# A change to a kernel

A Trainium2 kernel in Tile for eight cores. Each change is traced through the code before it is run; then its result is given, and at the end why.

## The inputs

From the reference program:

~~~python
D_MODEL = 1024
BATCH = 1
SEQ = 256
DEPTH = 2
GRID_W = 64
N_MIXERS = 2
NORM_EPS = 1e-6
ROPE_THETA = 10000.0
RET_HEADS = 4
RET_DK = 256
RET_DV = 512
RET_QK = RET_HEADS * RET_DK
RET_V = RET_HEADS * RET_DV
RET_CHUNK = 128
ATT_HEADS = 8
ATT_KV_HEADS = 2
ATT_HD = 128
ATT_GROUP = ATT_HEADS // ATT_KV_HEADS
ATT_Q = ATT_HEADS * ATT_HD
ATT_KV = ATT_KV_HEADS * ATT_HD
Q_BLOCK = 128
D_FF = 2816
N_EXPERTS = 8
TOP_K = 2
D_FF_EXPERT = 3584
kernel_name = 'hybrid_retention_gqa_moe_adaln_encoder'
_drawn_inputs = setup_float32
def setup_float32(seed: int = 0) -> dict:
    key = jax.random.key(0)
    ks = iter(jax.random.split(key, 40))
    D = D_MODEL
    def nrm(shape, scale):
        return jax.random.normal(next(ks), shape, jnp.float32) * scale
    def gain(n):
        return 1.0 + nrm((n,), 0.02)
    a = 5.0 + jnp.arange(RET_HEADS, dtype=jnp.float32)
    base_logit = jnp.log(2.0 ** a - 1.0)
    inp = {}
    inp['x'] = nrm((BATCH, SEQ, D), 1.0)
    inp['c'] = nrm((BATCH, D), 1.0)
    inp['l0_ada_w'] = nrm((D, 6 * D), 0.5 * D ** -0.5)
    inp['l0_ada_b'] = nrm((6 * D,), 0.01)
    inp['l0_norm1_g'] = gain(D)
    inp['l0_norm2_g'] = gain(D)
    inp['l0_ret_w_in'] = nrm((D, 2 * RET_QK + 2 * RET_V), D ** -0.5)
    inp['l0_ret_decay_logit'] = base_logit[None, :] + nrm((2, RET_HEADS), 0.01)
    inp['l0_ret_gn_g'] = gain(RET_V)
    inp['l0_ret_w_out'] = nrm((RET_V, D), RET_V ** -0.5)
    inp['l0_ffn_w_gate'] = nrm((D, D_FF), D ** -0.5)
    inp['l0_ffn_w_up'] = nrm((D, D_FF), D ** -0.5)
    inp['l0_ffn_w_down'] = nrm((D_FF, D), D_FF ** -0.5)
    inp['l1_ada_w'] = nrm((D, 6 * D), 0.5 * D ** -0.5)
    inp['l1_ada_b'] = nrm((6 * D,), 0.01)
    inp['l1_norm1_g'] = gain(D)
    inp['l1_norm2_g'] = gain(D)
    inp['l1_attn_w_qkv'] = nrm((D, ATT_Q + 2 * ATT_KV), D ** -0.5)
    inp['l1_attn_q_norm_g'] = gain(ATT_HD)
    inp['l1_attn_k_norm_g'] = gain(ATT_HD)
    inp['l1_attn_w_out'] = nrm((ATT_Q, D), ATT_Q ** -0.5)
    inp['l1_moe_w_router'] = nrm((D, N_EXPERTS), D ** -0.5)
    inp['l1_moe_b_router'] = nrm((N_EXPERTS,), 0.01)
    inp['l1_moe_w_gate'] = nrm((N_EXPERTS, D, D_FF_EXPERT), D ** -0.5)
    inp['l1_moe_w_up'] = nrm((N_EXPERTS, D, D_FF_EXPERT), D ** -0.5)
    inp['l1_moe_w_down'] = nrm((N_EXPERTS, D_FF_EXPERT, D), D_FF_EXPERT ** -0.5)
    inp['final_ada_w'] = nrm((D, 2 * D), 0.5 * D ** -0.5)
    inp['final_ada_b'] = nrm((2 * D,), 0.01)
    inp['final_norm_g'] = gain(D)
    return inp
def setup_float32(seed=0):
    import zlib
    import numpy as np
    out = dict(_drawn_inputs(seed))
    spreads = {}
    factors = {'l0_ada_b': 3.97,
     'l0_norm1_g': 5.802,
     'l0_norm2_g': 5.995,
     'l0_ret_gn_g': 6.686,
     'l1_ada_b': 4.733,
     'l1_norm1_g': 8.0,
     'l1_norm2_g': 18.632,
     'l1_attn_q_norm_g': 8.0,
     'l1_attn_k_norm_g': 8.0,
     'l1_moe_b_router': 29.209,
     'final_ada_b': 4.39,
     'final_norm_g': 7.756}
    for name, (base, spread) in spreads.items():
        noise = np.random.default_rng([zlib.crc32(name.encode()), seed]).standard_normal(out[name].shape)
        drawn = base * np.exp(spread * noise) if base else spread * noise
        out[name] = jnp.asarray(drawn.astype(out[name].dtype))
    for name, factor in factors.items():
        out[name] = (out[name] * factor).astype(out[name].dtype)
    return out
def setup_inputs():
    return {k: jnp.asarray(v).astype(jnp.bfloat16) for k, v in setup_float32(0).items()}
~~~

## The kernel

This version passes the check below. Parts that the changes do not touch are left out, as marked.

~~~python
import ml_dtypes
import numpy as np
from concourse import bass, mybir
BF = mybir.dt.bfloat16
F32 = mybir.dt.float32
F16 = mybir.dt.float16
I32 = mybir.dt.int32
ACT = mybir.ActivationFunctionType
ALU = mybir.AluOpType
AX = mybir.AxisListType
ENG = mybir.EngineType
EPS = 1e-6
ALL8 = ("core_a", "core_b", "hbm")
QUAD = ("core_a", "core_b")
def input_shard_spec():
    return {
        "l0_ada_w": (None, ALL8),
        "l0_ada_b": (ALL8,),
        "l1_ada_w": (None, ALL8),
        "l1_ada_b": (ALL8,),
        "final_ada_w": (None, ALL8),
        "final_ada_b": (ALL8,),
# ... lines 23 to 32 left out
def _tables():
    seq = 256
    row = np.repeat(np.arange(4, dtype=np.float32), 64)
    col = np.tile(np.arange(64, dtype=np.float32), 4)
    def axial(dim):
        half = dim // 2
        q = half // 2
        fr = 10000.0 ** (-np.arange(0, q, dtype=np.float32) * 2.0 / half)
        c, s = [], []
        for pos in (row, col):
            ang = pos[:, None] * fr[None, :]
            c += [np.cos(ang), np.cos(ang)]
            s += [-np.sin(ang), np.sin(ang)]
        return np.concatenate(c, 1), np.concatenate(s, 1)
    def tm(a):
        return a.reshape(2, 128, -1).transpose(1, 0, 2).reshape(128, -1)
    cr, sr = axial(256)
# ... lines 50 to 54 left out
    mb = (i < j).astype(np.float32) / 16.0
    ident = np.eye(128, dtype=np.float32)
    tri = (np.arange(128)[:, None] < np.arange(128)[None, :]).astype(np.float32)
    c0 = np.concatenate([ident, tri], 1)
    c1 = np.concatenate([tm(cr), tm(sr), tm(absd), tm(mf), tm(mb)], 1)
    ca32 = np.concatenate([tm(ca), tm(sa)], 1).astype(np.float32)
    iota = np.tile(np.arange(1, 257, dtype=np.float16)[None, :], (128, 1))
    bf = ml_dtypes.bfloat16
    return c0.astype(bf), c1.astype(np.float16), ca32, iota
def kernel(tc, ins, outs):
    nc = tc.nc
    out = outs[0]
    V, S, P, G, D = nc.vector, nc.scalar, nc.tensor, nc.gpsimd, nc.sync
# ... lines 68 to 70 left out
    ca_d = nc.inline_tensor(ca_np, name="catab")
    io_d = nc.inline_tensor(iota_np, name="iotatab")
    SLOT = 14336
    NSLOT = 7
    with tc.sbuf_pool(name="main", bufs=1) as pool:
        cur = [0]
        def at(off, shape, dt, name):
            return pool.tile(shape, dt, name=name, tag=name, offset=off)
        def size(shape, dt):
            n = int(np.prod(shape[1:])) * {BF: 2, F16: 2, F32: 4, I32: 4}[dt]
            return (n + 31) // 32 * 32
        class Region:
            def __init__(self, lo, hi):
                self.lo = self.p = lo
                self.hi = hi
            def t(self, shape, dt, name):
                o = self.p
                self.p += size(shape, dt)
                assert self.p <= self.hi, (name, self.p, self.hi)
                return at(o, shape, dt, name)
            def sub(self, n):
                o = self.p
                self.p += n
                assert self.p <= self.hi, (self.p, self.hi)
                return Region(o, o + n)
        root = Region(0, 207 * 1024)
        per = root.sub(17664)
        rem = root.sub(34 * 1024)
        tmpA = root.sub(17920)
        wdnr = root.sub(6144)
        ring = root.sub(SLOT * NSLOT)
        c0 = per.t([128, 256], BF, "c0")
        ident = c0[:, 0:128]
        tri = c0[:, 128:256]
        ident16 = per.t([128, 128], F16, "ident16")
        onesm = per.t([128, 128], BF, "onesm")
        ones1 = per.t([128, 128], BF, "ones1")
        iota = per.t([128, 256], F16, "iota")
        catab = per.t([128, 2, 2, 128], F32, "catab")
# ... lines 110 to 113 left out
        pay1 = per.t([128, 8], F32, "pay1")
        flat1 = per.t([128, 64], F32, "flat1")
        vrow = per.t([64, 128], BF, "vrow")
        vrow0 = per.t([16, 128], BF, "vrow0")
# ... lines 118 to 129 left out
        shfB = per.t([128, 1024], F32, "shfB")
# ... lines 131 to 135 left out
        grow = per.t([128, 4, 128], F32, "grow")
        r16 = per.t([128, 2], F32, "r16")
        x3t = per.t([128, 2, 128], F32, "x3t")
        bgu = per.t([128, 6], F32, "bgu")
        epsr = per.t([128, 1], F32, "epsr")
        wzero = per.t([128, 512], BF, "wzero")
        stz = per.t([128, 16], F32, "stz")
        m0AG = rem.t([128, 8, 6], F32, "m0AG")
        m1AG = rem.t([128, 8, 8], F32, "m1AG")
        gnAG = rem.t([128, 8, 16], F32, "gnAG")
        xx_lo = rem.p
        x1AG = rem.t([128, 8, 256], F16, "x1AG")
        x2AG = rem.t([128, 8, 256], F16, "x2AG")
        oAG = rem.t([128, 8, 256], F16, "oAG")
        x3AG = rem.t([128, 8, 156], F32, "x3AG")
        rxM = rem.t([128, 8, 256], BF, "rxM")
        uAG = rem.t([128, 8, 132], F32, "uAG")
        z1AG = rem.t([128, 8, 256], F16, "z1AG")
        f1AG = rem.t([128, 8, 256], F16, "f1AG")
        slot = [Region(ring.lo + i * SLOT, ring.lo + (i + 1) * SLOT) for i in range(NSLOT)]
        order = [2, 5, 6, 0, 3, 4, 1]
        mid = Region(slot[3].lo, slot[4].hi)
        last = Region(slot[5].lo, slot[6].hi)
        shared = [m0AG, m1AG, gnAG, z1AG, x1AG, f1AG, x2AG, oAG, x3AG, rxM, uAG]
        sp = D.partition_id()
        dvp = V.partition_id()
        acp = S.partition_id()
        gate = [None]
        def load(out, in_, **kw):
            d = D.dma_start(out=out, in_=in_, **kw)
            if gate[0] is not None:
                tc.add_manual_dep(d.ins, gate[0].ins.name, mybir.DependencyInfo(mybir.DependencyClass.Sync, mybir.DependencyReason.DATA), reason="gate")
                gate[0] = None
        def act_table(n):
            S.add_instruction(mybir.InstLoadActFuncSet(name=nc.get_next_instruction_name(), act_func_set_id=n, ins=[], outs=[]))
        xin = tmpA.t([128, 2, 1024], BF, "xin")
# ... lines 172 to 185 left out
        wdn = at(wdnr.lo, [128, 3, 1024], BF, "wdn")
        def col(ap, lo, n):
            return ap[:, bass.ds(lo, n)].rearrange("(k p) c -> p k c", p=128)
        man = tc.manual_schedule(engines={ENG.SP, ENG.PE, ENG.DVE, ENG.Activation, ENG.Pool})
        man.__enter__()
        act_table(6)
        S.dma_start(out=cT[:], in_=ins["c"].rearrange("o (p k) -> p (o k)", p=128))
        vlist = {"l0_norm2_g": (0, 8), "l1_norm1_g": (8, 8), "l1_norm2_g": (16, 8), "final_norm_g": (24, 8), "l1_ada_b": (32, 6), "final_ada_b": (38, 2), "l0_ret_gn_g": (40, 2)}
        def vload(q, n):
            o, c = vlist[n]
            q.dma_start(out=vrow[o:o + c], in_=ins[n].rearrange("(i p) -> i p", p=128))
        S.dma_start(out=c0[:], in_=c0_d[:, :])
        S.dma_start(out=vrow0[0:8], in_=ins["l0_norm1_g"].rearrange("(i p) -> i p", p=128))
        S.dma_start(out=vrow0[8:14], in_=ins["l0_ada_b"].rearrange("(i p) -> i p", p=128))
# ... lines 200 to 205 left out
        def load_win(i):
            load(win[:, :, i * 256:(i + 1) * 256], col(ins["l0_ret_w_in"], wbase[i], 256))
# ... lines 208 to 217 left out
        with tc.collective(replica_groups=[list(range(8))], shared_outs=[t[:] for t in shared], sems=len(shared)) as cc:
            sem_of = {id(t): cc.sems[i] for i, t in enumerate(shared)}
            def gather(dst, src):
                s = sem_of[id(dst)]
                inc = cc.remote_dma_broadcast_einops(dst[:], src, remote_sem=s, repeat="R p f -> S p R f")
                cc.wait_inc(s, inc, acquire=[dst[:]])
            def alltoall(dst, src):
                s = sem_of[id(dst)]
                inc = cc.remote_dma_broadcast_einops(dst[:], src, remote_sem=s, rearrange="R p S f -> S p R f")
                cc.wait_inc(s, inc, acquire=[dst[:]])
            def rsq(dst, src, scale=None):
                S.activation(out=dst, in_=src, func=ACT.Ln, scale=1.0 if scale is None else scale, bias=epsr[0:dst.shape[0], :])
                S.activation(out=dst, in_=dst, func=ACT.Exp, scale=-0.5)
            def sigm(t):
                S.activation(out=t, in_=t, func=ACT.Exp, scale=-1.0)
                S.activation(out=t, in_=t, func=ACT.Ln, bias=1.0)
                S.activation(out=t, in_=t, func=ACT.Exp, scale=-1.0)
            wt = {}
            todo = [(i, k) for i in range(12) for k in range(0, 8, 2)]
            def moe_load(n):
                for i, k in todo[:n]:
                    e, m = divmod(i, 3)
                    if (e, m) not in wt:
                        wt[e, m] = at(slot[order[i % NSLOT]].lo, [128, 8, 896] if m < 2 else [128, 7, 1024], BF, f"w{i}")
                    src = ins[("l1_moe_w_gate", "l1_moe_w_up", "l1_moe_w_down")[m]][e].rearrange("(k p) c -> p k c", p=128)
                    hi = min(k + 2, 8 if m < 2 else 7)
                    load(wt[e, m][:, k:hi], src[:, k:hi])
                del todo[:n]
            with tc.psum_pool(name="psA", bufs=8) as ps, tc.sbuf_pool(name="small", bufs=2) as sm:
                def pt(shape, dt=F32, name="ps"):
                    return ps.tile(shape, dt, name=name, tag="ps")
                def warm(n):
                    pw_ = pt([128, 512], name="pwarm")
                    for _ in range(n):
                        P.matmul(pw_[:], lhsT=wzero[:, 0:128], rhs=wzero[:], start=True, stop=True)
                ssx = sm.tile([128, 2], F32, name="ssx")
                rsx = sm.tile([128, 2], F32, name="rsx")
# ... lines 255 to 274 left out
                def matvec(dst, w, bias, n):
                    pm = pt([128, 8], name="pm")
                    for i in range(n):
                        for k in range(8):
                            P.matmul(pm[:, i:i + 1], lhsT=w[:, k, i * 128:(i + 1) * 128], rhs=cA[:, k:k + 1], start=k == 0, stop=k == 7)
                    return V.tensor_tensor(out=dst, in0=pm[:, 0:n], in1=bias, op=ALU.add)
# ... lines 281 to 298 left out
                DT = sm.tile([128, 512], F32, name="DT", bufs=1)
                DB = sm.tile([128, 512], F32, name="DB", bufs=1, tag="DB")
# ... lines 301 to 315 left out
                def vmm(dst, c, t):
                    for k in range(8):
                        P.matmul(dst[:, t], lhsT=hT[:, k, t * 128:(t + 1) * 128], rhs=win[:, k, c:c + 256], start=k == 0, stop=k == 7)
# ... lines 319 to 323 left out
                vsb = sm.tile([128, 2, 256], F16, name="vsb", tag="gt")
                for t in range(2):
                    t1 = sm.tile([128, 2, 256], F32, name="t1", bufs=1, tag="t1")
                    t2 = sm.tile([128, 2, 256], F32, name="t2", bufs=1, tag="t2")
                    qr = sm.tile([128, 2, 256], F16, name="qr")
# ... lines 329 to 343 left out
                sd = sm.tile([128, 2, 256], F16, name="sd", tag="ut")
# ... lines 345 to 363 left out
                xg_ = sm.tile([128, 2, 256], F32, name="xg_", bufs=1, tag="t1")
                V.tensor_scalar(out=xg_[:], in0=pg[:], scalar1=-80.0, scalar2=None, op0=ALU.max)
                sg = sm.tile([128, 2, 256], F32, name="sg", bufs=1)
# ... lines 367 to 375 left out
                gpair = sm.tile([128, 2, 16], F32, name="gpair", bufs=1)
                V.tensor_copy(gpair[:], gnAG[:, bass.ds((dvp // 2) * 2, 2), :])
                mv = sm.tile([128, 2, 2], F32, name="mv", bufs=1)
                rgn = sm.tile([128, 2], F32, name="rgn", bufs=1)
                nmr = sm.tile([128, 1], F32, name="nmr", bufs=1)
                zt = sm.tile([128, 2, 256], F16, name="zt", tag="qk")
                yn = sm.tile([128, 2, 256], F32, name="yn", bufs=1, tag="t2")
                gst = sm.tile([128, 2, 2, 6], F32, name="gst", bufs=1)
# ... lines 384 to 392 left out
                zT = [sm.tile([128, 256], F16, name=f"zT{c}", tag="av", bufs=3) for c in range(2)]
# ... lines 394 to 401 left out
                def spread(dst, pieces, buf):
                    for i, p_ in enumerate(pieces):
                        S.copy(out=buf[:, 2 * i], in_=p_[:, 0])
                        last_ = V.tensor_copy(buf[:, 2 * i + 1], p_[:, 1])
                    alltoall(dst, buf[:])
                    gate[0] = last_
                def collect(src):
                    p_ = pt([128, 256], name="pc")
                    for r in range(8):
                        P.matmul(p_[:], lhsT=ident16[:], rhs=src[:, r], start=r == 0, stop=r == 7)
                    return p_
# ... lines 413 to 440 left out
                def resid(dst, src, gate_, pm):
                    last_inst[0] = V.scalar_tensor_tensor(out=dst, in0=pm, scalar=gate_, in1=src, op0=ALU.mult, op1=ALU.add)
                last_inst = [None]
                pc = collect(z1AG)
                xb = sm.tile([128, 256], F16, name="xb")
# ... lines 446 to 460 left out
                def squares(src, dst):
                    for k4 in range(4):
                        if k4 % 2 == 0:
                            S.activation(out=dst[:, 2 * k4:2 * k4 + 2], in_=src[:, 2 * k4:2 * k4 + 2], func=ACT.Square)
                        else:
                            V.tensor_tensor(out=dst[:, 2 * k4:2 * k4 + 2], in0=src[:, 2 * k4:2 * k4 + 2], in1=src[:, 2 * k4:2 * k4 + 2], op=ALU.mult)
                sq = at(tmpA.lo, [128, 8, 256], BF, "sq")
                squares(x1AG, sq)
                rb = sm.tile([128, 256], F32, name="rb", bufs=1)
# ... lines 470 to 484 left out
                for c, (a, b) in enumerate(fch):
                    w = b - a
                    gu = sm.tile([128, 2, 256], F32, name="gu", tag="gu")
                    eg = sm.tile([128, 256], F32, name="eg")
                    av = sm.tile([128, 256], F16, name="av", bufs=3)
# ... lines 490 to 510 left out
                bq = sm.tile([128, 256], F32, name="bq", bufs=1, tag="sg")
# ... lines 512 to 517 left out
                bv = sm.tile([128, 1], F32, name="bv", bufs=1)
# ... lines 519 to 523 left out
                gC = sm.tile([128, 2, 2, 128], F32, name="gC", bufs=1, tag="t1")
                gS = sm.tile([128, 2, 2, 128], F32, name="gS", bufs=1, tag="t2")
                def half(ap, r):
                    return ap.rearrange("p a (h r f) -> p a h r f", h=2, r=2)[:, :, :, r]
                for t in range(2):
                    G.tensor_tensor(out=gC[:, t], in0=qg[:], in1=catab[:, 0, t].unsqueeze(1).broadcast_to([128, 2, 128]), op=ALU.mult)
                    for pr in range(2):
                        G.tensor_tensor(out=half(gS[:, t], pr), in0=half(qg[:], 1 - pr), in1=catab[:, 1, t].rearrange("p (h r f) -> p h r f", h=2, r=2)[:, :, pr].unsqueeze(1).broadcast_to([128, 2, 2, 32]), op=ALU.mult)
                warm(2)
                pc2 = collect(f1AG)
                xb2 = sm.tile([128, 256], F16, name="xb")
                resid(xb2[:], x1T[:], mods0[:, 5:6], pc2[:])
# ... lines 536 to 540 left out
                load(brow[:], ins["l1_moe_b_router"][:].partition_broadcast(128))
                moe_load(7)
                resid(x2T[:], x1T[:], mods0[:, 5:6], pc2[:])
                warm(6)
                isc = float(128 ** -0.5)
                sq2 = at(tmpA.lo, [128, 8, 256], BF, "sq2")
                squares(x2AG, sq2)
                pq = []
                pr_ = pt([128, 2], name="pr_")
                for t in range(2):
                    p_ = pt([128, 384], name="pq")
                    for k in range(8):
                        P.matmul(p_[:], lhsT=x2AG[:, k, t * 128:(t + 1) * 128], rhs=wqs[:, k], start=k == 0, stop=k == 7)
                    pq.append(p_)
                    if t == 0:
                        for t_ in range(2):
                            for k in range(8):
                                P.matmul(pr_[:, t_:t_ + 1], lhsT=sq2[:, k, t_ * 128:(t_ + 1) * 128], rhs=onesm[:, 0:1], start=k == 0, stop=k == 7)
                r2 = sm.tile([128, 2], F32, name="r2", bufs=1)
                rsq(r2[:], pr_[:])
                qTk = sm.tile([128, 2, 256], F16, name="qTk", tag="qr")
                vt = sm.tile([128, 2, 128], F16, name="vt", bufs=1)
                rq = sm.tile([128, 2, 2], F32, name="rq", bufs=1)
                ssq = sm.tile([128, 2, 2], F32, name="ssq", bufs=1)
                qn = [sm.tile([128, 2, 128], F16, name="qn") for _ in range(2)]
                scq = sm.tile([128, 128], F32, name="scq", bufs=1)
                qks, u1s, u2s = [], [], []
                for t in range(2):
                    qk = sm.tile([128, 2, 128], F32, name="qk")
                    V.scalar_tensor_tensor(out=qk[:].rearrange("p a d -> p (a d)"), in0=pq[t][:, 0:256], scalar=r2[:, t:t + 1], in1=bq[:], op0=ALU.mult, op1=ALU.add)
                    qks.append(qk)
                for t in range(2):
# ... lines 573 to 576 left out
                    u1 = sm.tile([128, 2, 128], F32, name="u1", tag="gt")
                    u2 = sm.tile([128, 2, 128], F32, name="u2", tag="ut")
# ... lines 579 to 588 left out
                rqs = sm.tile([128, 2], F32, name="rqs", bufs=1)
                V.tensor_scalar(out=rqs[:], in0=rq[:, :, 0], scalar1=isc, scalar2=None, op0=ALU.mult)
                pTs = sm.tile([128, 2, 256], F16, name="pTs", tag="qr")
                ppt = [pt([128, 256], F16, name="ppt") for _ in range(2)]
                mx = sm.tile([128, 2], F32, name="mx", bufs=1)
                sme = sm.tile([128, 2], F32, name="sme", bufs=1)
# ... lines 595 to 600 left out
                for it in range(2):
                    V.reduce_max(out=mx[:, it:it + 1], in_=pss_[it][:], axis=AX.X)
                    V.scalar_tensor_tensor(out=mx[:, it:it + 1], in0=mx[:, it:it + 1], scalar=-1.0, in1=rqs[:, it:it + 1], op0=ALU.mult, op1=ALU.mult)
                    pe_ = sm.tile([128, 256], F32, name="pe_", tag="gt")
# ... lines 605 to 608 left out
                for it in range(2):
                    V.reciprocal(out=sme[:, it:it + 1], in_=sme[:, it:it + 1])
                    pn = sm.tile([128, 256], F16, name="pn")
# ... lines 612 to 619 left out
                ob = sm.tile([128, 256], F16, name="ob", bufs=1)
# ... lines 621 to 625 left out
                x3p = sm.tile([128, 156], F32, name="x3p", bufs=1)
# ... lines 627 to 631 left out
                for i, c in enumerate((mods1[:, 2:3], mods1[:, 5:6], own5[:, 4:5], own5[:, 3:4])):
                    dg = sm.tile([128, 128], F16, name="dg")
# ... lines 634 to 639 left out
                x2t = sm.tile([128, 2, 128], F32, name="x2t", bufs=1)
# ... lines 641 to 649 left out
                xb3 = sm.tile([128, 256], F16, name="xb")
# ... lines 651 to 653 left out
                for t in range(2):
                    P.matmul(plg[:, t], lhsT=xb3[:, t * 128:(t + 1) * 128], rhs=wrs[:], start=True, stop=True)
                V.tensor_tensor(out=x3t[:], in0=x3t[:], in1=x2t[:], op=ALU.add)
                sq3 = sm.tile([128, 128], F32, name="sq3", tag="pe_")
                for t in range(2):
                    S.activation(out=sq3[:], in_=x3t[:, t], func=ACT.Square, accum_out=x3p[:, 152 + t:153 + t])
                V.tensor_tensor(out=x3p[:, 0:128].bitcast(F16).rearrange("p (t d) -> p t d", t=2), in0=x3t[:], in1=grow[:, 3:4].broadcast_to([128, 2, 128]), op=ALU.mult)
                gate[0] = V.tensor_copy(x3p[:, 128:144], plg[:].rearrange("p t e -> p (t e)"))
                gather(x3AG, x3p[:])
                for h2 in range(2):
                    psf = pt([128, 512], name="psf")
                    for k4 in range(4):
                        k = h2 * 4 + k4
                        dg = sm.tile([128, 128], F16, name="dg")
                        V.tensor_scalar(out=dg[:], in0=ident16[:], scalar1=flat1[:, 48 + k:49 + k], scalar2=None, op0=ALU.mult)
                        P.matmul(psf[:, k4 * 128:(k4 + 1) * 128], lhsT=ones1[:], rhs=dg[:], start=True, stop=True)
                    S.copy(out=shfB[:, h2 * 512:(h2 + 1) * 512], in_=psf[:])
            tmpB = Region(tmpA.lo, tmpA.hi)
            PT = [tmpB.t([128, 2, 256], BF, f"PT{e}") for e in range(4)]
            x3r = at(xx_lo, [128, 2, 8, 128], F16, "x3r")
            Q = tmpB.t([128, 4, 2, 256], F16, "Q")
            moo = tmpB.t([128, 8, 2, 128], BF, "moo")
            ys3 = tmpB.t([128, 2, 1024], BF, "ys3")
            moe_load(len(todo))
            with tc.psum_pool(name="psB", bufs=1) as pp, tc.sbuf_pool(name="moe", bufs=2) as ms:
                wa = [pp.tile([128, 512], F32, name=f"wa{i}") for i in range(4)]
                wb = [pp.tile([128, 512], F32, name=f"wb{i}") for i in range(4)]
                for i, t in enumerate(wa):
                    if i % 2:
                        S.activation(out=t[:], in_=wzero[:], func=ACT.Copy)
                    else:
                        V.memset(t[:], 0.0)
                def small(shape, name, dt=F32):
                    return ms.tile(shape, dt, name=name, bufs=1)
                for t in wb:
                    V.memset(t[:], 0.0)
                own = bass.ds((dvp % 2) * 4, 4)
                red = small([128, 26], "red")
                V.reduce_sum(out=red[:], in_=x3AG[:, :, 128:154].rearrange("p r c -> p c r"), axis=AX.X)
                r3 = small([128, 2], "r3")
                rsq(r3[:], red[:, 24:26], 1.0 / 1024.0)
                V.tensor_scalar(out=r16[:], in0=r3[:], scalar1=16.0, scalar2=None, op0=ALU.mult)
                S.activation(out=x3r[:, 1], in_=x3AG[:, :, 64:128].bitcast(F16), func=ACT.Copy, scale=r16[:, 1:2])
                V.tensor_tensor(out=brt[:], in0=red[:, 16:24], in1=brow[:], op=ALU.add)
                L = small([128, 2, 8], "L")
                m8 = small([128, 2, 8], "m8")
                mk = small([128, 2, 2, 4], "mk")
                mb = small([128, 2, 4], "mb", BF)
                for t in range(2):
                    V.scalar_tensor_tensor(out=L[:, t], in0=red[:, t * 8:(t + 1) * 8], scalar=r3[:, t:t + 1], in1=brt[:], op0=ALU.mult, op1=ALU.add)
                for t in range(2):
                    V.max(out=m8[:, t], in_=L[:, t])
                for t in range(2):
                    V.tensor_scalar(out=mb[:, t], in0=L[:, t, own], scalar1=m8[:, t, 1:2], scalar2=None, op0=ALU.is_ge)
                ppos = wb[3][:, 0:16].rearrange("p (a b) -> p a b", a=4)
                P.matmul(ppos[:, 0], lhsT=tri, rhs=mb[:, 0], start=True, stop=True)
                P.matmul(ppos[:, 1], lhsT=tri, rhs=mb[:, 1], start=True, stop=False)
                P.matmul(ppos[:, 1], lhsT=ones1[:], rhs=mb[:, 0], start=False, stop=True)
                P.matmul(ppos[:, 2], lhsT=ones1[:], rhs=mb[:, 0], start=True, stop=False)
                P.matmul(ppos[:, 2], lhsT=ones1[:], rhs=mb[:, 1], start=False, stop=True)
                V.tensor_scalar(out=x3r[:, 0], in0=x3AG[:, :, 0:64].bitcast(F16), scalar1=r16[:, 0:1], scalar2=None, op0=ALU.mult)
                pos1 = small([128, 2, 4], "pos1")
                V.scalar_tensor_tensor(out=pos1[:], in0=ppos[:, 0:2], scalar=1.0, in1=mb[:], op0=ALU.add, op1=ALU.mult)
                def one_hot(e):
                    for t in range(2):
                        V.tensor_scalar(out=PT[e][:, t], in0=iota[:], scalar1=pos1[:, t, e:e + 1], scalar2=None, op0=ALU.is_equal)
                one_hot(0)
                cnt = small([1, 2, 4], "cnt", I32)
                cf = small([1, 4], "cf")
                V.tensor_scalar(out=cnt[:, 0], in0=ppos[0:1, 2], scalar1=1.0, scalar2=256.0, op0=ALU.max, op1=ALU.min)
                V.tensor_scalar(out=cf[:], in0=ppos[0:1, 2], scalar1=128.5, scalar2=511.0, op0=ALU.is_gt, op1=ALU.mult)
                V.tensor_scalar(out=cnt[:, 1], in0=cf[:], scalar1=1.0, scalar2=None, op0=ALU.add)
                nv = [P.value_load(cnt[0:1, 0, e:e + 1], min_val=1, max_val=256) for e in range(4)]
                n2 = [P.value_load(cnt[0:1, 1, e:e + 1], min_val=1, max_val=512) for e in range(4)]
                sr, sr2 = [], []
                for e in range(4):
                    sr.append(P.shape_register(2 * e))
                    P.move_shape([sr[e]], [[(1, nv[e])]])
                    sr2.append(P.shape_register(2 * e + 1))
                    P.move_shape([sr2[e]], [[(1, n2[e])]])
                def dispatch(e, xe, g, w):
                    for k in (2 * g, 2 * g + 1):
                        o = w[:, (k % 2) * 256:(k % 2) * 256 + 256]
                        for t in range(2):
                            P.matmul(o.shape_from_register(sr[e]), lhsT=x3r[:, t, k], rhs=PT[e][:, t].shape_from_register(sr[e]), start=t == 0, stop=t == 1)
                    S.activation(out=xe[:, 2 * g], in_=w[:, 0:256], func=ACT.Identity, bias=flat1[:, 24 + 2 * g:25 + 2 * g])
                    V.tensor_scalar(out=xe[:, 2 * g + 1], in0=w[:, 256:512], scalar1=flat1[:, 25 + 2 * g:26 + 2 * g], scalar2=None, op0=ALU.add)
                xe = ms.tile([128, 8, 256], BF, name="xe")
                for g in range(4):
                    dispatch(0, xe, g, wb[g])
                df = small([128, 2], "df")
                pw2 = small([128, 2, 2], "pw2")
                V.tensor_tensor(out=df[:], in0=m8[:, :, 0], in1=m8[:, :, 1], op=ALU.subtract)
                S.activation(out=df[:], in_=df[:], func=ACT.Exp, scale=-1.0)
                act_table(18)
                V.tensor_scalar(out=df[:], in0=df[:], scalar1=1.0, scalar2=None, op0=ALU.add)
                V.reciprocal(out=pw2[:, :, 0], in_=df[:])
                V.tensor_scalar(out=pw2[:, :, 1], in0=pw2[:, :, 0], scalar1=-1.0, scalar2=1.0, op0=ALU.mult, op1=ALU.add)
                wc = small([128, 2, 4], "wc")
                for t in range(2):
                    V.tensor_scalar(out=mk[:, t, 0], in0=L[:, t, own], scalar1=m8[:, t, 0:1], scalar2=pw2[:, t, 0:1], op0=ALU.is_equal, op1=ALU.mult)
                    V.tensor_scalar(out=mk[:, t, 1], in0=L[:, t, own], scalar1=m8[:, t, 1:2], scalar2=pw2[:, t, 1:2], op0=ALU.is_equal, op1=ALU.mult)
                V.tensor_tensor(out=wc[:], in0=mk[:, :, 0], in1=mk[:, :, 1], op=ALU.add)
                ys = []
                def combine(e):
                    for b in range(2):
                        for t in range(2):
                            for h in range(2):
                                o = wa[t * 2 + h][:]
                                rr = ys[e][:, b, h * 512:(h + 1) * 512]
                                if b:
                                    o, rr = o.shape_from_register(sr2[e]), rr.shape_from_register(sr2[e])
                                P.matmul(o, lhsT=Q[:, e, b, t * 128:(t + 1) * 128], rhs=rr, start=e == 0 and b == 0, stop=e == 3 and b == 1)
                for e in range(4):
                    ae = ms.tile([128, 7, 256], BF, name="ae")
                    xn = ms.tile([128, 8, 256], BF, name="xe") if e < 3 else None
                    PW = ms.tile([128, 2, 256], F16, name="PW", bufs=1)
                    for f in range(7):
                        w = wa[f % 4]
                        for u in range(2):
                            for k in range(8):
                                P.matmul(w[:, u * 256:u * 256 + 256].shape_from_register(sr[e]), lhsT=wt[e, u][:, k, f * 128:(f + 1) * 128], rhs=xe[:, k].shape_from_register(sr[e]), start=k == 0, stop=k == 7)
                        sgm = ms.tile([128, 256], F32, name="sgm")
                        S.activation(out=sgm[:], in_=w[:, 0:256], func=ACT.Silu)
                        V.tensor_tensor(out=ae[:, f], in0=w[:, 256:512], in1=sgm[:], op=ALU.mult)
                        if f == 0 and e < 3:
                            one_hot(e + 1)
                        elif f == 1:
                            for t in range(2):
                                V.tensor_scalar(out=PW[:, t], in0=iota[:], scalar1=pos1[:, t, e:e + 1], scalar2=wc[:, t, e:e + 1], op0=ALU.is_equal, op1=ALU.mult)
                        elif f == 2:
                            pq_ = wb[2][:].bitcast(F16)[:, 0:512].rearrange("p (b c) -> p b c", b=2)
                            for b in range(2):
                                for t in range(2):
                                    P.transpose(pq_[:, b, t * 128:(t + 1) * 128], PW[:, t, b * 128:(b + 1) * 128], ident16[:])
                            S.copy(out=Q[:, e], in_=pq_)
                        elif f >= 3 and e < 3:
                            dispatch(e + 1, xn, f - 3, wb[2 + f % 2])
                    if e == 3:
                        for c in range(3):
                            combine(c)
                    ys.append(ys3 if e == 3 else ms.tile([128, 2, 1024], BF, name=f"ys{e}", bufs=1))
                    for b in range(2):
                        for f in range(7):
                            for h in range(2):
                                o = wb[2 * b + h][:]
                                rr = wt[e, 2][:, f, h * 512:(h + 1) * 512]
                                if b:
                                    o, rr = o.shape_from_register(sr2[e]), rr.shape_from_register(sr2[e])
                                P.matmul(o, lhsT=ae[:, f, b * 128:(b + 1) * 128], rhs=rr, start=f == 0, stop=f == 6)
                    for b in range(2):
                        S.copy(out=ys[e][:, b, 0:512], in_=wb[2 * b][:])
                        V.tensor_copy(ys[e][:, b, 512:1024], wb[2 * b + 1][:])
                    xe = xn
                act_table(6)
                combine(3)
                for t in range(2):
                    for h in range(2):
                        i_ = wa[t * 2 + h][:].rearrange("p (s d) -> p s d", s=4)
                        S.copy(out=moo[:, h * 4:h * 4 + 2, t], in_=i_[:, 0:2])
                        V.tensor_copy(moo[:, h * 4 + 2:h * 4 + 4, t], i_[:, 2:4])
                alltoall(rxM, moo[:].rearrange("p s t d -> p s (t d)"))
                psm = wb[0][:, 0:256].rearrange("p (t d) -> p t d", t=2)
                for r in range(8):
                    P.matmul(wb[0][:, 0:256], lhsT=ident, rhs=rxM[:, r], start=r == 0, stop=r == 7)
                x4 = small([128, 2, 128], "x4")
                payu = small([128, 132], "payu")
                V.memset(payu[:, 130:132], 0.0)
                V.tensor_tensor(out=x4[:], in0=psm, in1=grow[:, 1:2].broadcast_to([128, 2, 128]), op=ALU.mult)
                V.tensor_tensor(out=x4[:], in0=x4[:], in1=x3t[:], op=ALU.add)
                sq4 = small([128, 128], "sq4")
                for t in range(2):
                    S.activation(out=sq4[:], in_=x4[:, t], func=ACT.Square, accum_out=payu[:, 128 + t:129 + t])
                V.tensor_tensor(out=payu[:, 0:128].bitcast(BF).rearrange("p (t d) -> p t d", t=2), in0=x4[:], in1=grow[:, 2:3].broadcast_to([128, 2, 128]), op=ALU.mult)
                gather(uAG, payu[:])
                ss5 = small([128, 2], "ss5")
                V.reduce_sum(out=ss5[:], in_=uAG[:, :, 128:130].rearrange("p r t -> p t r"), axis=AX.X)
                r5 = small([128, 2], "r5")
                rsq(r5[:], ss5[:], 1.0 / 1024.0)
                ofin = ms.tile([128, 2, 1024], BF, name="ofin", tag="xe")
                for t in range(2):
                    for h in range(2):
                        o = ofin[:, t, h * 512:(h + 1) * 512].rearrange("p (r d) -> p r d", r=4)
                        V.scalar_tensor_tensor(out=o, in0=uAG[:, h * 4:(h + 1) * 4, t * 64:(t + 1) * 64].bitcast(BF), scalar=r5[:, t:t + 1], in1=shfB[:, h * 512:(h + 1) * 512].rearrange("p (r d) -> p r d", r=4), op0=ALU.mult, op1=ALU.add)
                    D.dma_start(out=out[0, t * 128:(t + 1) * 128, :], in_=ofin[:, t])
                man.__exit__(None, None, None)
~~~

## The check

Each version is built for the chip and then run in the instruction-level simulator with its race detector on. The run must end, and the outputs must be finite and agree with the reference within bounds. A version can fail by a data race, a semaphore race, a deadlock, NaN or inf, wrong values, a read of memory that it has not written, or a refusal by the build. The simulator fills memory that was never written with NaN and refuses most reads of bytes that still belong to an earlier tile. Tile gives a tile its slot at its first write; tiles of one tag take their slots in the order in which the code first writes them, while other ready work may be reordered; a deadlock over slots is found when the kernel is built. The race detector takes semaphore waits and drains, with what follows from them, as order. Queue order serves between TensorE's matmuls and transposes, except in the row-tile case below; on another engine it does not order a compute instruction's write after an earlier compute instruction's read, whatever the distance. It also counts as data races, when nothing orders them, two engines on one PSUM bank and 32-partition quadrant, reads included; two matmuls from different row tiles of one tiling mode into one bank and quadrant; and two Pool instructions in which different Q7 cores both read or both write the same 16 partitions, the cores being counted from each operand's start partition. A wait on an engine's compute instruction covers its earlier compute instructions. Most reads of SBUF or PSUM bytes last written under another tensor's name are refused, padding included.

## Change 1, to the kernel above

~~~diff
--- before.py
+++ after.py
@@ -71,7 +71,7 @@
     ca_d = nc.inline_tensor(ca_np, name="catab")
     io_d = nc.inline_tensor(iota_np, name="iotatab")
     SLOT = 14336
-    NSLOT = 7
+    NSLOT = 8
     with tc.sbuf_pool(name="main", bufs=1) as pool:
         cur = [0]
         def at(off, shape, dt, name):
@@ -98,7 +98,7 @@
         rem = root.sub(34 * 1024)
         tmpA = root.sub(17920)
         wdnr = root.sub(6144)
-        ring = root.sub(SLOT * NSLOT)
+        ring = root.sub(SLOT * 7)
         c0 = per.t([128, 256], BF, "c0")
         ident = c0[:, 0:128]
         tri = c0[:, 128:256]
@@ -144,16 +144,17 @@
         m1AG = rem.t([128, 8, 8], F32, "m1AG")
         gnAG = rem.t([128, 8, 16], F32, "gnAG")
         xx_lo = rem.p
+        z1AG = rem.t([128, 8, 256], F16, "z1AG")
+        f1AG = rem.t([128, 8, 256], F16, "f1AG")
         x1AG = rem.t([128, 8, 256], F16, "x1AG")
         x2AG = rem.t([128, 8, 256], F16, "x2AG")
+        oAG_off = rem.p
         oAG = rem.t([128, 8, 256], F16, "oAG")
         x3AG = rem.t([128, 8, 156], F32, "x3AG")
         rxM = rem.t([128, 8, 256], BF, "rxM")
         uAG = rem.t([128, 8, 132], F32, "uAG")
-        z1AG = rem.t([128, 8, 256], F16, "z1AG")
-        f1AG = rem.t([128, 8, 256], F16, "f1AG")
-        slot = [Region(ring.lo + i * SLOT, ring.lo + (i + 1) * SLOT) for i in range(NSLOT)]
-        order = [2, 5, 6, 0, 3, 4, 1]
+        slot = [Region(ring.lo + i * SLOT, ring.lo + (i + 1) * SLOT) for i in range(7)] + [Region(xx_lo, xx_lo + SLOT)]
+        order = [2, 5, 6, 0, 3, 4, 1, 7]
         mid = Region(slot[3].lo, slot[4].hi)
         last = Region(slot[5].lo, slot[6].hi)
         shared = [m0AG, m1AG, gnAG, z1AG, x1AG, f1AG, x2AG, oAG, x3AG, rxM, uAG]
@@ -541,7 +542,15 @@
                 load(brow[:], ins["l1_moe_b_router"][:].partition_broadcast(128))
                 moe_load(7)
                 resid(x2T[:], x1T[:], mods0[:, 5:6], pc2[:])
-                warm(6)
+                for h2 in range(2):
+                    psf = pt([128, 512], name="psf")
+                    for k4 in range(4):
+                        k = h2 * 4 + k4
+                        dg = sm.tile([128, 128], F16, name="dg")
+                        V.tensor_scalar(out=dg[:], in0=ident16[:], scalar1=flat1[:, 48 + k:49 + k], scalar2=None, op0=ALU.mult)
+                        P.matmul(psf[:, k4 * 128:(k4 + 1) * 128], lhsT=ones1[:], rhs=dg[:], start=True, stop=True)
+                    S.copy(out=shfB[:, h2 * 512:(h2 + 1) * 512], in_=psf[:])
+                warm(3)
                 isc = float(128 ** -0.5)
                 sq2 = at(tmpA.lo, [128, 8, 256], BF, "sq2")
                 squares(x2AG, sq2)
@@ -660,33 +669,23 @@
                 V.tensor_tensor(out=x3p[:, 0:128].bitcast(F16).rearrange("p (t d) -> p t d", t=2), in0=x3t[:], in1=grow[:, 3:4].broadcast_to([128, 2, 128]), op=ALU.mult)
                 gate[0] = V.tensor_copy(x3p[:, 128:144], plg[:].rearrange("p t e -> p (t e)"))
                 gather(x3AG, x3p[:])
-                for h2 in range(2):
-                    psf = pt([128, 512], name="psf")
-                    for k4 in range(4):
-                        k = h2 * 4 + k4
-                        dg = sm.tile([128, 128], F16, name="dg")
-                        V.tensor_scalar(out=dg[:], in0=ident16[:], scalar1=flat1[:, 48 + k:49 + k], scalar2=None, op0=ALU.mult)
-                        P.matmul(psf[:, k4 * 128:(k4 + 1) * 128], lhsT=ones1[:], rhs=dg[:], start=True, stop=True)
-                    S.copy(out=shfB[:, h2 * 512:(h2 + 1) * 512], in_=psf[:])
             tmpB = Region(tmpA.lo, tmpA.hi)
             PT = [tmpB.t([128, 2, 256], BF, f"PT{e}") for e in range(4)]
-            x3r = at(xx_lo, [128, 2, 8, 128], F16, "x3r")
+            x3r = at(oAG_off, [128, 2, 8, 128], F16, "x3r")
             Q = tmpB.t([128, 4, 2, 256], F16, "Q")
             moo = tmpB.t([128, 8, 2, 128], BF, "moo")
             ys3 = tmpB.t([128, 2, 1024], BF, "ys3")
+            us = at(wdnr.lo, [128, 2, 384], F32, "us")
             moe_load(len(todo))
             with tc.psum_pool(name="psB", bufs=1) as pp, tc.sbuf_pool(name="moe", bufs=2) as ms:
                 wa = [pp.tile([128, 512], F32, name=f"wa{i}") for i in range(4)]
                 wb = [pp.tile([128, 512], F32, name=f"wb{i}") for i in range(4)]
-                for i, t in enumerate(wa):
-                    if i % 2:
-                        S.activation(out=t[:], in_=wzero[:], func=ACT.Copy)
-                    else:
-                        V.memset(t[:], 0.0)
+                for t in wa:
+                    S.activation(out=t[:], in_=wzero[:], func=ACT.Copy)
+                for _ in range(9):
+                    P.matmul(wb[0][:], lhsT=wzero[:, 0:128], rhs=wzero[:], start=True, stop=True)
                 def small(shape, name, dt=F32):
                     return ms.tile(shape, dt, name=name, bufs=1)
-                for t in wb:
-                    V.memset(t[:], 0.0)
                 own = bass.ds((dvp % 2) * 4, 4)
                 red = small([128, 26], "red")
                 V.reduce_sum(out=red[:], in_=x3AG[:, :, 128:154].rearrange("p r c -> p c r"), axis=AX.X)
@@ -706,31 +705,29 @@
                 for t in range(2):
                     V.tensor_scalar(out=mb[:, t], in0=L[:, t, own], scalar1=m8[:, t, 1:2], scalar2=None, op0=ALU.is_ge)
                 ppos = wb[3][:, 0:16].rearrange("p (a b) -> p a b", a=4)
+                P.matmul(ppos[:, 2], lhsT=ones1[:], rhs=mb[:, 0], start=True, stop=False)
+                P.matmul(ppos[:, 2], lhsT=ones1[:], rhs=mb[:, 1], start=False, stop=True)
                 P.matmul(ppos[:, 0], lhsT=tri, rhs=mb[:, 0], start=True, stop=True)
                 P.matmul(ppos[:, 1], lhsT=tri, rhs=mb[:, 1], start=True, stop=False)
                 P.matmul(ppos[:, 1], lhsT=ones1[:], rhs=mb[:, 0], start=False, stop=True)
-                P.matmul(ppos[:, 2], lhsT=ones1[:], rhs=mb[:, 0], start=True, stop=False)
-                P.matmul(ppos[:, 2], lhsT=ones1[:], rhs=mb[:, 1], start=False, stop=True)
-                V.tensor_scalar(out=x3r[:, 0], in0=x3AG[:, :, 0:64].bitcast(F16), scalar1=r16[:, 0:1], scalar2=None, op0=ALU.mult)
+                cnt = small([1, 2, 4], "cnt", I32)
+                cf = small([1, 4], "cf")
+                V.tensor_scalar(out=cnt[:, 0], in0=ppos[0:1, 2], scalar1=1.0, scalar2=256.0, op0=ALU.max, op1=ALU.min)
                 pos1 = small([128, 2, 4], "pos1")
                 V.scalar_tensor_tensor(out=pos1[:], in0=ppos[:, 0:2], scalar=1.0, in1=mb[:], op0=ALU.add, op1=ALU.mult)
                 def one_hot(e):
                     for t in range(2):
                         V.tensor_scalar(out=PT[e][:, t], in0=iota[:], scalar1=pos1[:, t, e:e + 1], scalar2=None, op0=ALU.is_equal)
                 one_hot(0)
-                cnt = small([1, 2, 4], "cnt", I32)
-                cf = small([1, 4], "cf")
-                V.tensor_scalar(out=cnt[:, 0], in0=ppos[0:1, 2], scalar1=1.0, scalar2=256.0, op0=ALU.max, op1=ALU.min)
+                V.tensor_scalar(out=x3r[:, 0], in0=x3AG[:, :, 0:64].bitcast(F16), scalar1=r16[:, 0:1], scalar2=None, op0=ALU.mult)
                 V.tensor_scalar(out=cf[:], in0=ppos[0:1, 2], scalar1=128.5, scalar2=511.0, op0=ALU.is_gt, op1=ALU.mult)
                 V.tensor_scalar(out=cnt[:, 1], in0=cf[:], scalar1=1.0, scalar2=None, op0=ALU.add)
-                nv = [P.value_load(cnt[0:1, 0, e:e + 1], min_val=1, max_val=256) for e in range(4)]
-                n2 = [P.value_load(cnt[0:1, 1, e:e + 1], min_val=1, max_val=512) for e in range(4)]
-                sr, sr2 = [], []
-                for e in range(4):
-                    sr.append(P.shape_register(2 * e))
-                    P.move_shape([sr[e]], [[(1, nv[e])]])
-                    sr2.append(P.shape_register(2 * e + 1))
-                    P.move_shape([sr2[e]], [[(1, n2[e])]])
+                sr = [P.shape_register(2 * e) for e in range(4)]
+                sr2 = [P.shape_register(2 * e + 1) for e in range(4)]
+                def extent(reg, b, e):
+                    v = nc.values_load(cnt[0:1, b, e:e + 1], engines=(ENG.PE,), min_val=1, max_val=(256, 512)[b], skip_runtime_bounds_check_because="cnt is clamped to 1..256 (row 0) and is 1 or 512 (row 1) by construction")
+                    P.move_shape([reg], [[(1, v)]])
+                extent(sr[0], 0, 0)
                 def dispatch(e, xe, g, w):
                     for k in (2 * g, 2 * g + 1):
                         o = w[:, (k % 2) * 256:(k % 2) * 256 + 256]
@@ -755,15 +752,25 @@
                     V.tensor_scalar(out=mk[:, t, 1], in0=L[:, t, own], scalar1=m8[:, t, 1:2], scalar2=pw2[:, t, 1:2], op0=ALU.is_equal, op1=ALU.mult)
                 V.tensor_tensor(out=wc[:], in0=mk[:, :, 0], in1=mk[:, :, 1], op=ALU.add)
                 ys = []
-                def combine(e):
-                    for b in range(2):
-                        for t in range(2):
-                            for h in range(2):
-                                o = wa[t * 2 + h][:]
-                                rr = ys[e][:, b, h * 512:(h + 1) * 512]
+                def down(e, ae, halves):
+                    y = ys3 if e == 3 else ms.tile([128, 2, 1024], BF, name=f"ys{e}", bufs=1)
+                    ys.append(y)
+                    for b, hs in ((1, (0, 1)),) + (((0, (0,)), (0, (1,))) if halves else ((0, (0, 1)),)):
+                        for f in range(7):
+                            for h in hs:
+                                o = wb[2 * b + h][:]
+                                rr = wt[e, 2][:, f, h * 512:(h + 1) * 512]
                                 if b:
                                     o, rr = o.shape_from_register(sr2[e]), rr.shape_from_register(sr2[e])
-                                P.matmul(o, lhsT=Q[:, e, b, t * 128:(t + 1) * 128], rhs=rr, start=e == 0 and b == 0, stop=e == 3 and b == 1)
+                                P.matmul(o, lhsT=ae[:, f, b * 128:(b + 1) * 128], rhs=rr, start=f == 0, stop=f == 6)
+                        if len(hs) == 2:
+                            S.copy(out=y[:, b, 0:512], in_=wb[2 * b][:])
+                            V.tensor_copy(y[:, b, 512:1024], wb[2 * b + 1][:])
+                        else:
+                            h = hs[0]
+                            S.copy(out=y[:, b, h * 512:h * 512 + 288], in_=wb[h][:, 0:288])
+                            V.tensor_copy(y[:, b, h * 512 + 288:(h + 1) * 512], wb[h][:, 288:512])
+                prev = None
                 for e in range(4):
                     ae = ms.tile([128, 7, 256], BF, name="ae")
                     xn = ms.tile([128, 8, 256], BF, name="xe") if e < 3 else None
@@ -778,41 +785,46 @@
                         V.tensor_tensor(out=ae[:, f], in0=w[:, 256:512], in1=sgm[:], op=ALU.mult)
                         if f == 0 and e < 3:
                             one_hot(e + 1)
+                            extent(sr[e + 1], 0, e + 1)
                         elif f == 1:
+                            if prev is not None:
+                                down(e - 1, prev, False)
+                            extent(sr2[e], 1, e)
                             for t in range(2):
                                 V.tensor_scalar(out=PW[:, t], in0=iota[:], scalar1=pos1[:, t, e:e + 1], scalar2=wc[:, t, e:e + 1], op0=ALU.is_equal, op1=ALU.mult)
-                        elif f == 2:
-                            pq_ = wb[2][:].bitcast(F16)[:, 0:512].rearrange("p (b c) -> p b c", b=2)
+                        if f == 5:
+                            pq_ = wb[0][:].bitcast(F16)[:, 0:512].rearrange("p (b c) -> p b c", b=2)
                             for b in range(2):
                                 for t in range(2):
                                     P.transpose(pq_[:, b, t * 128:(t + 1) * 128], PW[:, t, b * 128:(b + 1) * 128], ident16[:])
                             S.copy(out=Q[:, e], in_=pq_)
-                        elif f >= 3 and e < 3:
-                            dispatch(e + 1, xn, f - 3, wb[2 + f % 2])
-                    if e == 3:
-                        for c in range(3):
-                            combine(c)
-                    ys.append(ys3 if e == 3 else ms.tile([128, 2, 1024], BF, name=f"ys{e}", bufs=1))
-                    for b in range(2):
-                        for f in range(7):
-                            for h in range(2):
-                                o = wb[2 * b + h][:]
-                                rr = wt[e, 2][:, f, h * 512:(h + 1) * 512]
-                                if b:
-                                    o, rr = o.shape_from_register(sr2[e]), rr.shape_from_register(sr2[e])
-                                P.matmul(o, lhsT=ae[:, f, b * 128:(b + 1) * 128], rhs=rr, start=f == 0, stop=f == 6)
-                    for b in range(2):
-                        S.copy(out=ys[e][:, b, 0:512], in_=wb[2 * b][:])
-                        V.tensor_copy(ys[e][:, b, 512:1024], wb[2 * b + 1][:])
+                        if f >= 3 and e < 3:
+                            dispatch(e + 1, xn, f - 3, wb[(2, 3, 1, 2)[f - 3]])
+                    prev = ae
                     xe = xn
-                act_table(6)
-                combine(3)
-                for t in range(2):
-                    for h in range(2):
+                def combine(e, b, h):
+                    for t in range(2):
+                        o = wa[t * 2 + h][:]
+                        rr = ys[e][:, b, h * 512:(h + 1) * 512]
+                        if b:
+                            o, rr = o.shape_from_register(sr2[e]), rr.shape_from_register(sr2[e])
+                        P.matmul(o, lhsT=Q[:, e, b, t * 128:(t + 1) * 128], rhs=rr, start=e == 0 and b == 0, stop=e == 3 and b == 0)
+                for h in (1, 0):
+                    for c in range(3):
+                        for b in range(2):
+                            combine(c, b, h)
+                down(3, prev, True)
+                for h in range(2):
+                    for b in (1, 0):
+                        combine(3, b, h)
+                    for t in range(2):
                         i_ = wa[t * 2 + h][:].rearrange("p (s d) -> p s d", s=4)
                         S.copy(out=moo[:, h * 4:h * 4 + 2, t], in_=i_[:, 0:2])
                         V.tensor_copy(moo[:, h * 4 + 2:h * 4 + 4, t], i_[:, 2:4])
+                act_table(6)
                 alltoall(rxM, moo[:].rearrange("p s t d -> p s (t d)"))
+                for _ in range(10):
+                    P.matmul(wb[1][:], lhsT=wzero[:, 0:128], rhs=wzero[:], start=True, stop=True)
                 psm = wb[0][:, 0:256].rearrange("p (t d) -> p t d", t=2)
                 for r in range(8):
                     P.matmul(wb[0][:, 0:256], lhsT=ident, rhs=rxM[:, r], start=r == 0, stop=r == 7)
@@ -832,8 +844,10 @@
                 rsq(r5[:], ss5[:], 1.0 / 1024.0)
                 ofin = ms.tile([128, 2, 1024], BF, name="ofin", tag="xe")
                 for t in range(2):
-                    for h in range(2):
-                        o = ofin[:, t, h * 512:(h + 1) * 512].rearrange("p (r d) -> p r d", r=4)
-                        V.scalar_tensor_tensor(out=o, in0=uAG[:, h * 4:(h + 1) * 4, t * 64:(t + 1) * 64].bitcast(BF), scalar=r5[:, t:t + 1], in1=shfB[:, h * 512:(h + 1) * 512].rearrange("p (r d) -> p r d", r=4), op0=ALU.mult, op1=ALU.add)
+                    def cols(ap, a, b):
+                        return ap[:, a * 128:b * 128].rearrange("p (r d) -> p r d", d=128)
+                    S.activation(out=cols(us[:, t], 0, 3), in_=uAG[:, 5:8, t * 64:(t + 1) * 64].bitcast(BF), func=ACT.Copy, scale=r5[:, t:t + 1])
+                    G.tensor_tensor(out=ofin[:, t, 640:1024], in0=us[:, t], in1=shfB[:, 640:1024], op=ALU.add)
+                    V.scalar_tensor_tensor(out=cols(ofin[:, t], 0, 5), in0=uAG[:, 0:5, t * 64:(t + 1) * 64].bitcast(BF), scalar=r5[:, t:t + 1], in1=cols(shfB, 0, 5), op0=ALU.mult, op1=ALU.add)
                     D.dma_start(out=out[0, t * 128:(t + 1) * 128, :], in_=ofin[:, t])
                 man.__exit__(None, None, None)
~~~

### Trace

1. The hunks, in order.
 - `NSLOT` becomes 8 and `ring` stays `SLOT * 7`.
 - `z1AG` and `f1AG` move to `xx_lo`, ahead of `x1AG`; `slot[7]` lies at `xx_lo`; `order` gains 7.
 - The `shfB` block (tags `dg`, `ps`) moves before `squares(x2AG, sq2)`; `warm(6)` becomes `warm(3)`.
 - `x3r` moves to `oAG_off`; `us` is new at `wdnr.lo`.
 - All four `wa` tiles are now filled by ScalarE; nine matmuls write `wb[0]`; the `wb` memset loop goes.
 - The `ppos`, `cnt` and `x3r` instructions are reordered; `extent` replaces the up-front register loads.
 - `down` is delayed by one expert; `Q` goes through `wb[0]` at f=5; dispatch uses banks `wb[2], wb[3], wb[1], wb[2]`.
 - `combine` is split by half; ten filler matmuls go to `wb[1]`; the final output is split over ScalarE, GpSimd and VectorE.

2. Slot 7. Each fp16 gather tile takes 8*256*2 = 4096 bytes. `z1AG`, `f1AG`, `x1AG`, `x2AG` fill 0..16383 from `xx_lo`, and `oAG` starts at 16384. `SLOT` is 14336, so w7 ends inside `x2AG`. Does it overrun `oAG` or `x3AG`? No: 14336 < 16384. The order of the members changes but the total in `rem` does not, so its space is unchanged. `moe_load(7)` takes only the next seven pairs of `todo`; w7 comes in a later call. Peers' remote writes into these four tiles are awaited with `acquire` before their local readers, and Tile orders w7's load behind those readers.

3. Ring reuse. `order[i % 8]` gives w0..w7 distinct slots; w8 takes w0's, w9 w1's, w10 w2's, w11 w3's. w10 needs the end of `down(0)`, which is issued in e=1 at f=1 and needs only w2. w11 is queued behind it and needs w3, read in e=1. Is there a cycle? w10 and w11 are first needed in e=3, so none appears.

4. `x3r` at `oAG_off` is 2*8*128*2 = 4096 bytes, exactly `oAG`. Its halves are written by the ScalarE Copy and the VectorE multiply before dispatch reads them. `us` is 2*384*4 = 3072 bytes, within the 6144 of `wdnr`. ScalarE writes columns 0..383 of each `us[:, t]` before GpSimd reads them, under that name. GpSimd touches only SBUF there (`us`, `shfB`, `ofin`), so the rule against PSUM is kept.

5. `shfB` moved up reads `flat1[:, 48 + k]`. The lines filling `flat1` are left out and are not judged. `dg` and `psf` use the same tags as before, and each `psf` is fully written over 4*128 = 512 columns before its copy.

6. `ppos` order. The group in columns 8..11 now runs first: start, then accumulate. Only after it stops do the other groups start in the same bank. The Trainium skill's PSUM page says a starting matmul clears the bits of the bank, not data, so the finished sum survives. Columns 4..7 run last with start then accumulate. This closes on that page's statement.

7. The bank fills. The new lines are `for t in wa: S.activation(out=t[:], in_=wzero[:], func=ACT.Copy)` and nine matmuls with `wb[0][:]` as output, 512 columns. So `wa[0..3]` and `wb[0]` are wholly written under their own names. The removed `for t in wb: V.memset(t[:], 0.0)` was the full write of `wb[1]`, `wb[2]`, `wb[3]`. Does another line fill those before a full read?

8. Follow `wb[1]`. `psB` takes eight tiles of one bank each, all of PSUM, after `psA` with its eight banks closed. The next lines touching `wb` are `ppos` (columns 0..11 of `wb[3]`) and then `dispatch(0, xe, g, wb[g])`.
 - g=0: `wb[0]`, wholly written by the fillers, is safe.
 - g=1: k=2 writes `wb[1][:, 0:256].shape_from_register(sr[0])`, k=3 likewise from column 256. `extent(sr[0], 0, 0)` sets the extent to `cnt[0, 0, 0]`, the number of tokens routed to the core's first expert.
 - Then `S.activation(out=xe[:, 2 * g], in_=w[:, 0:256], ...)` reads all 256 columns, and VectorE reads 256..511.
 With 256 tokens, top 2 of 8 experts, the mean count is 64. For 64, columns 64..255 and 320..511 of `wb[1]` have never been written as `wb[1]`; the bank still carries a `psA` tile's bytes.

9. Could the count be 256 and close this? That needs every token to pick this expert on the core; the bias spread is about 0.29 and the logits vary per token, so it is not credible, and two different first experts would both need it. The filler matmuls to `wb[1]` come only after `alltoall(rxM, ...)`, far too late. Hence the read at g=1 takes another tile's bytes, which the check refuses.

10. g=2 and g=3 repeat it: `wb[2]` has nothing beyond its two extents, and `wb[3]` only the `ppos` columns besides. `down` at b=1 also reads all 512 columns of `wb[2]` and `wb[3]` after an extent of 1 or 512, so the missing fill would matter there again. The garbage itself would hardly reach a result, since `xe` is read only up to `sr[e]`; the fault is the read.

11. The rest of the loop. `sr[e + 1]` is set at f=0, before its dispatch at f=3. `sr2[e]` is set at f=1 after `down(e - 1)` has used `sr2[e - 1]`. `ae` has two buffers; e=2's first write needs `down(0)`, traced in e=1. `PW` with one buffer is read at f=5 and rewritten at f=1 of the next expert. `combine` starts each `wa` bank with c=0, b=0 over 512 columns, and ends with e=3, b=0. Tile's per-bank dependencies keep PE, ScalarE and VectorE apart on `wb`, so no race appears.

12. Weighing. Slots, registers, accumulation and the new GpSimd work all close. One fault is left, met on every schedule: the first expert's g=1 dispatch reads full width from a bank written only up to the count. The forecast is a refused read of another tile's bytes in `wb[1]`, ahead of any value comparison.

Verdict before the run: it reads memory that it has not written, or goes out of bounds (chance of passing: 10 in 100).

### Result

The version read memory that it had not written, or went out of bounds.

~~~text
concourse.bass_interp.WorkerFailure: Worker process crashed during simulation: 1 (exit code 1), 2 (exit code 1), 3 (exit code 1), 4 (exit code 1), 5 (exit code 1), 6 (exit code 1), 7 (exit code 1)
Worker 1 raised RuntimeError: Attempt to read data for psum tensor wb1_1198 (id: 69) accessed memory that's potentially conflicting with
- pwarm_1101 (line 249, id: 60)
(The other workers' errors are in this exception's `raised`, and on stderr.)
~~~

## Trying a fix

Steps 7 to 10 found it: `wb1_1198` is `wb[1]`, and `pwarm_1101` is the `warm` tile that wrote the bank under psA. The removed `wb` memset must return for `wb[1]`, `wb[2]` and `wb[3]`; the fillers cover only `wb[0]`.

~~~diff
--- before.py
+++ after.py
@@ -683,4 +683,6 @@
                 for t in wa:
                     S.activation(out=t[:], in_=wzero[:], func=ACT.Copy)
+                for t in wb[1:]:
+                    V.memset(t[:], 0.0)
                 for _ in range(9):
                     P.matmul(wb[0][:], lhsT=wzero[:, 0:128], rhs=wzero[:], start=True, stop=True)
~~~

Three memsets write all 512 columns of `wb[1]`, `wb[2]` and `wb[3]` under their own names before `ppos` and the first dispatch, so the reads beyond the count find zeros. They add no space and touch other banks than the fillers and ScalarE's fills, and Tile orders the later matmuls behind them. The risk left is a fault hidden so far, in the delayed `down`, slot 7, the early `shfB` with its left-out `flat1` lines, or the split output. Chance of passing: 82 in 100.

The patched version passed the check.

The run confirms that filling `wb[1]`, `wb[2]` and `wb[3]` suffices for the check; it was not run on a chip. It proves no hunk by itself. The patch cures the undefined read and takes back three of the four removed memsets of `wb`, ahead of `reduce_sum`; ScalarE copies beside the `wa` fills would be another place. The forecast's "find zeros" is too wide: `wb[3]` also holds `ppos` in columns 0..11.

## Why change 1 failed

The rule that decides is the refusal of a read of bytes last written under another tensor's name; it comes from the stated check. Before the change, `for t in wb: V.memset(t[:], 0.0)` gave all columns of the four banks a write under their own names, so a register-held extent could stay short of the full-width evacuation. The message does not name the reading instruction; likely it is one of the two at g=1.

On a chip the stale columns would be read without complaint. By the printed code they reach no result: the matmuls read `xe` only up to `sr[e]`, and `combine` reads `ys[e][:, 1]` only up to `sr2[e]`. So the patch gives the read defined bytes, which the check asks for, and should change no output value; no chip run tests this.

The trace in hindsight. Steps 8 and 9 decided it, and the runs bear them out.

Step 10's "`xe` is read only up to `sr[e]`" is true of the printed code, where the gate and up matmuls are its only readers. The step does not follow `ae`: `ae[:, f]` is then written from all 256 columns of each half of `w`, a `wa` bank, and `down` takes `ae[:, f, b * 128:(b + 1) * 128]` whole as `lhsT`. Columns of `wa` past the count therefore reach rows of `ys`; zero rows in `Q` remove them only if they are finite. Change 1 still fills all four `wa` banks with zeros first, so this path is no part of its fault.

Step 5 left the filling of `flat1` open; the patched version keeps the early `shfB` block and passes. Step 8's mean of 64 is only an estimate for the first expert. Step 10's further banks, `wb[2]` and `wb[3]`, are filled in the patched version too, so no run shows them failing alone.

To carry over. When a change removes or narrows a fill of PSUM tiles, check every tile of the group: where matmuls write a register-held extent and the evacuation reads the full width, something must first write the rest under that tile's name.
